# A change to a kernel

A Trainium2 kernel in raw Bass. Each change is traced through the code before it is run; then its result is given, and at the end why.

## The inputs

From the reference program:

~~~python
D_MODEL = 2048
BATCH = 1
SEQ = 256
DEPTH = 1
HG_HEADS = 8
HG_KDIM = 128
HG_VDIM = 128
HG_QF = HG_HEADS * HG_KDIM
HG_WIDTH = HG_HEADS * HG_VDIM
HG_CHUNK = 64
AT_HEADS = 16
AT_KV_HEADS = 2
AT_HEAD_DIM = 64
AT_GROUP = AT_HEADS // AT_KV_HEADS
AT_WIDTH = AT_HEADS * AT_HEAD_DIM
AT_KV_WIDTH = AT_KV_HEADS * AT_HEAD_DIM
WINDOW = 128
BLOCK = 128
D_FF = 4 * D_MODEL
EPS = 1e-6
SPLIT_SIZES = (HG_QF, HG_QF, HG_WIDTH, HG_WIDTH, AT_WIDTH, AT_KV_WIDTH, AT_KV_WIDTH, D_MODEL, D_MODEL)
D_IN = sum(SPLIT_SIZES)
N_DIFF_HEADS = 8
DIFF_QK_DIM = 64
DIFF_V_DIM = 2 * DIFF_QK_DIM
N_DSA_HEADS = 8
DSA_HEAD_DIM = 128
N_IDX_HEADS = 16
IDX_DIM = 64
INDEX_TOPK = 256
D_FF_2 = ((8 * D_MODEL // 3 + 255) // 256) * 256
ROPE_THETA = 500000.0
ROPE_FRACTION = 4
Q_BLOCK = 128
ADA_CHUNKS = 6
RMS_EPS = 1e-6
DIFF_Q = N_DIFF_HEADS * 2 * DIFF_QK_DIM
DIFF_K = N_DIFF_HEADS * 2 * DIFF_QK_DIM
DIFF_V = N_DIFF_HEADS * DIFF_V_DIM
DSA_Q = N_DSA_HEADS * DSA_HEAD_DIM
IDX_K = IDX_DIM
def setup_inputs(seed=0):
    out = dict(first_inputs(seed))
    for name, value in second_inputs(seed + 1).items():
        if name != "x":
            out[name + "_2"] = value
    return out
def setup_inputs(seed=0):
    import zlib
    import numpy as np
    out = dict(_drawn_inputs(seed))
    spreads = {}
    factors = {'q_norm': 3.48,
     'k_norm': 3.366,
     'sinks': 6.792,
     'g_attn_pre_2': 3.259,
     'g_attn_post_2': 4.676,
     'g_ffn_pre_2': 3.479,
     'g_ffn_post_2': 4.841,
     'lambda_q1_2': 64.0,
     'lambda_k1_2': 200.0,
     'lambda_q2_2': 4.103,
     'g_diff_sub_2': 5.543}
    for name, (base, spread) in spreads.items():
        noise = np.random.default_rng([zlib.crc32(name.encode()), seed]).standard_normal(out[name].shape)
        drawn = base * np.exp(spread * noise) if base else spread * noise
        out[name] = __import__('jax').numpy.asarray(drawn.astype(out[name].dtype))
    for name, factor in factors.items():
        out[name] = (out[name] * factor).astype(out[name].dtype)
    return out
~~~

## The kernel

This version passes the check below. Parts that the changes do not touch are left out, as marked.

~~~python
from contextlib import ExitStack
import numpy as np
import concourse.bass as bass
from concourse import mybir
F32 = mybir.dt.float32
F32R = mybir.dt.float32r
I32 = mybir.dt.int32
ACT = mybir.ActivationFunctionType
ALU = mybir.AluOpType
AX = mybir.AxisListType
P = 128
T = 256
D = 2048
ND = D // P
# ... lines 15 to 21 left out
Z_HQ, Z_HF, Z_HI, Z_HG, Z_AQ, Z_AK, Z_AV, Z_AK_RAW, Z_MIX = 0, 8, 16, 24, 32, 40, 42, 43, 32
Z_DQ, Z_DK, Z_DV, Z_SQ, Z_SK, Z_SV, Z_IQ, Z_IKW, Z_IK, Z_FF2 = 0, 8, 16, 24, 32, 33, 34, 42, 43, 32
C_NMIX, C_NFFN, C_GAPRE, C_GAPOST, C_GFPRE, C_GFPOST, C_C, C_LB, C_HG, C_GD, C_QN, C_KN = (
    0, 16, 32, 48, 64, 80, 96, 112, 120, 121, 122, 123)
NCOL = 124
HALF = 1024
KT_PANEL = 4
class Layer:
    def __init__(self, before, steps, wide=None):
# ... lines 31 to 70 left out
RAW_SLOTS = 4
PANEL_INC = 64
N_VECTORS = 14
N_SMALL = 10
def build(nc, x, norm_mix, w_in, lb_logits, hg_norm, q_norm, k_norm, sinks, w_hg_out, w_at_out,
# ... lines 76 to 84 left out
    with ctx:
# ... lines 86 to 92 left out
        turned_r = at("turned_r", [P, 2, P], F32, 96)
# ... lines 94 to 97 left out
        xin = at("xin", [P, 2, D], F32, 124)
        xn = at("xn", [P, 2, D], F32, 140)
# ... lines 100 to 102 left out
        te = at("te", [P, 4, T], F32, 172)
# ... lines 104 to 118 left out
        ident = at("ident", [P, P], F32, 199)
# ... lines 120 to 125 left out
        ones = at("ones", [P, P], F32, 200)
        rstd = at("rstd", [P, 2, T], F32, 200.5)
# ... lines 128 to 130 left out
        cols = at("cols", [P, NCOL + 96], F32, 203.5)
# ... lines 132 to 142 left out
        eps = sm_cols[:, 32:33]
# ... lines 144 to 151 left out
        x_sum, x_root = sm_cols[:, 60:62], sm_cols[:, 62:64]
# ... lines 153 to 180 left out
        gs = at("gs", [P, 2, 512], F32, 168)
# ... lines 182 to 196 left out
        ps = ctx.enter_context(nc.psum_tensor("ps", [P, 8, 512], F32))
        sems = {}
        def sem(name):
            if name not in sems:
                sems[name] = ctx.enter_context(nc.semaphore(name))
            return sems[name]
        raw_loaded = [sem(f"raw_loaded{i}") for i in range(RAW_SLOTS)]
        wh_ready, wl_ready, half_used = sem("wh_ready"), sem("wl_ready"), sem("half_used")
        tile_done, half_copied, tile_summed = sem("tile_done"), sem("half_copied"), sem("tile_summed")
        ada_loaded = [sem(f"ada_loaded{i}") for i in range(4)]
# ... lines 207 to 213 stand in the diff
            return v[:, k0:k0 + (kt or v.shape[1]), :]
        win, win2 = kview(w_in), kview(w_in_2)
        G_HG, G_AT = 5376, 5376 + D
        @block.sync
        def _(sp):
            slots = raw[:].rearrange("p s (k n) -> p s k n", k=KT_PANEL)
            def load(p, slot, parts):
                sp.wait_ge(wl_ready, 2 * p + 2)
                for n, (c0, width, src) in enumerate(parts):
                    inc = 16 if n < len(parts) - 1 else PANEL_INC - 16 * n
# ... lines 224 to 231 stand in the diff
                sp.dma_start(dst, src).then_inc(signal, 16)
            def small_arrays():
                small(rows1[:], b_ada_2[0].rearrange("(r p) -> r p", p=P), vectors_loaded)
                for c, v in ((C_NFFN, norm_ffn), (C_GAPRE, g_attn_pre_2),
# ... lines 236 to 238 left out
                    small(rows2[c:c + r.shape[0], :], r, vectors_loaded)
                for h in range(2):
                    small(rows2[C_QN:C_QN + 1, 64 * h:64 * h + 64], q_norm, vectors_loaded)
# ... lines 242 to 250 left out
                sp.dma_start(hmask[:], k_hmask).then_inc(sem("masks_loaded"), 16)
                sp.dma_start(scan1[:], k_scan).then_inc(sem("masks_loaded"), 16)
                assert list(loads.values()) == [N_VECTORS, N_SMALL], loads
            for i in range(0, 5):
                for s in range(2):
# ... lines 256 to 261 stand in the diff
            whg, wat = kview(w_hg_out), kview(w_at_out)
            for s in range(8):
                c0 = (G_HG, G_AT)[s % 2] + 512 * (s // 2)
                for k in range(4):
                    load(LG.panel + 4 * s + k, k, [(0, 512, ks(win, k)[:, :, c0:c0 + 512])])
            for q in range(4):
                for i, w in enumerate((whg, wat)):
# ... lines 269 to 321 left out
            for q in range(4):
                sp.wait_ge(sem("row_updated"), 8 + q + 1)
                sp.dma_start(out[0, 0:P, 512 * q:512 * q + 512], x_back[:, 0, 512 * q:512 * q + 512]
                             ).then_inc(sem("out_stored"), 16)
            sp.wait_ge(sem("out_stored"), 128)
# ... lines 327 to 358 left out
        def bank(t, n):
            return 4 * (t % 2) + n
        @block.tensor
        def _(pe):
            def step(p, dp, t, dt, tiles, rhs, panels=4, split=None, after={}):
                pe.wait_ge(tile_summed, 4 * (t + dt) + 4)
# ... lines 365 to 386 left out
            def across(a, p, panels, b, lhs, split=None, after={}, apart=0):
# ... lines 388 to 406 left out
                for h in range(last + 1 - apart):
# ... lines 408 to 410 left out
                    if h in after:
                        after[h]()
# ... lines 413 to 418 left out
            def from_hs(n, k):
                return hs[:, k, :]
# ... lines 421 to 427 stand in the diff
                                          start=True, stop=True)
                mm.then_inc(sem("norm_summed"), 1)
            def out_turn(q):
                pe.wait_ge(across_summed, 2 * q + 2)
                for i in range(2):
                    for a in range(2):
                        k = 4 * q + 2 * i + a
                        for t in range(2):
                            mm = nc.tensor.transpose(ps[:, (4, 6, 0, 2)[q] + i, a * T + t * P:a * T + (t + 1) * P],
                                                     x_rows[:, t, k * P:(k + 1) * P], ident[:])
                    mm.then_inc(sem("rows_turned"), 1)
            def rows_turn(f, j, tokens=(0, 1)):
                src, b = (a_rows, f_rows)[f], 4 * f + j % 4
                if j >= 4:
                    pe.wait_ge(sem("hs_value"), ND * f + 2 * (j - 4) + 2)
# ... lines 443 to 466 left out
            def pair_spreads(ns, banks, part=None):
                pe.wait_ge(sem("set_inverted"), PN_SETS.index(ns) + 1)
                for i, n in enumerate(ns):
                    if part is not None and n not in part:
                        continue
                    if i >= len(banks):
                        pe.wait_ge(sem("pair_normed"), n - len(banks) + 1)
                    for a in range(2):
                        c = P * (pair_norms[n][2] + a)
                        mm = nc.tensor.matmul(ps[:, banks[i % len(banks)], a * T:(a + 1) * T],
# ... lines 477 to 493 stand in the diff
                nc.tensor.transpose(ps[:, 4, P:P + NCOL], rows2[:], ident[0:NCOL, 0:NCOL]
# ... lines 495 to 506 stand in the diff
            for s in range(2, 4):
                step(4 * s, 0, s, 0, FULL, from_hs)
            for d in range(2):
                pe.wait_ge(tile_summed, 20 + 4 * d)
                across(d, 16 + 4 * d, 4, 4 * d, normed_part)
            for s in range(6, 10):
                if s < 8:
                    pe.wait_ge(sem("v_ready"), 2 * s - 10)
                step(4 * s, 0, s - 2, 0, FULL, from_hs)
            def query_sums():
                pe.wait_ge(tile_summed, 4 * 9 + 4)
# ... lines 518 to 534 left out
            def hg_states(h):
# ... lines 536 to 538 left out
                else:
                    pe.wait_ge(sem("v_ready"), 4)
# ... lines 541 to 593 left out
            def swa_mix(u):
                g, heads = unit_heads(u)
                pe.wait_ge(sem("v_ready"), 5)
                pe.wait_ge(SWA["pt_ready"], 2 * (u + 1))
                for j, m in enumerate(heads):
                    dst = ps[half(m), 6, 0:T]
# ... lines 600 to 605 left out
            def heads_of_first(n):
# ... lines 607 to 623 left out
                if n == 25:
                    pe.wait_ge(sem("v_ready"), 5)
# ... lines 626 to 636 left out
            for s in range(8):
                if s < 2:
                    pe.wait_ge(tile_summed, 4 * LY.step + 4 + 4 * s)
                else:
                    pe.wait_ge(sem("gate_copied"), 2 * s - 2)
                across(2 + s, LG.panel + 4 * s, 4, (2, 0)[s % 2], normed_part,
                       after={h: heads_of_first_after(8 * s + h) for h in range(8)})
# ... lines 644 to 659 left out
            for q in range(4):
                if q == 1:
                    pe.wait_ge(sem("gate_copied"), 16)
                if q >= 2:
                    pe.wait_ge(sem("hs_lo"), ND * FILL_MIXED + 4 * q - 4)
# ... lines 665 to 671 left out
            for d in range(4):
                if d in (0, 2):
                    pe.wait_ge(sem("hs_lo"), ND * FILL_MIXED + (12, 16)[d // 2])
                across(18 + d, L4.panel + 4 * d, 4, (4, 6, 0, 2)[d], mixed_part,
                       split=(sem("hs_lo"), ND * FILL_MIXED) if d == 0 else None,
                       after={2: out_turn_after(d - 1) if d else mixed_turn_after(3)})
            def ffn_chunk(c):
                t = LF1.step + 4 * c
                for s in range(4):
                    if s < 2:
                        pe.wait_ge(across_summed, 8 * c + 4 + 4 * s)
# ... lines 683 to 689 stand in the diff
                pe.wait_ge(tile_summed, 4 * (t + 4) + 4)
                for d in range(4):
                    if d == 2:
                        pe.wait_ge(tile_summed, 4 * (t + 4) + 8)
# ... lines 694 to 698 left out
            def index_prepare():
                pe.wait_ge(tile_summed, 4 * L8B.step + 8)
# ... lines 701 to 707 left out
            def index_scores(i):
                if i == 0:
                    pe.wait_ge(sem("rope_done"), 6)
                    pe.wait_ge(sem("v_ready"), 7)
# ... lines 712 to 766 left out
            def diff_mix(u):
                pe.wait_ge(DIFF["pt_ready"], u + 1)
                pe.wait_ge(sem("v_ready"), 9 if u < 4 else 11)
# ... lines 770 to 800 left out
            step(L7.panel, 0, L7.step, 0, FULL, from_hs, split=(sem("hs_lo"), ND * FILL_A),
                 after={h: turn_after(0, 3 + h) for h in range(5)})
            step(L7.panel + 4, 0, L7.step + 1, 0, FULL, from_hs)
            step(L7.panel + 8, 0, L7.step + 2, 0, FULL[:2] + [(2 * P, 80)], from_hs)
            def narrow_step(i):
                p = L7N.panel + 4 * i
                if i == 0:
                    pe.wait_ge(tile_summed, 4 * L8B.step + 4)
# ... lines 809 to 836 left out
            for d in range(2):
                pe.wait_ge(sem("proj_copied"), 22 + 2 * d)
                across(38 + d, L7V.panel + 4 * d, 4, 2 * d, values_part,
                       after={h: heads_after(72 + 8 * d + h) for h in range(8)})
            pe.wait_ge(sem("hs_lo"), ND * FILL_ATT + 8)
            for s in range(4):
                if s < 2:
                    pe.wait_ge(sem("v_ready"), 9 + 2 * s)
                else:
                    pe.wait_ge(across_copied, 2 * s - 2)
                across(40 + s, L8A.panel + 2 * s, 2, 2 * (s % 2), dsa_part,
                       after={h: heads_after(88 + 4 * s + h) for h in range(4)})
            for s in range(4):
# ... lines 850 to 853 left out
                across(44 + s, L8B.panel + 2 * s, 2, 2 * s, diff_part,
                       split=(sem("hs_lo"), ND * FILL_ATT + 8) if s == 0 else None, apart=4 if s == 3 else 0)
            rows_turns(1)
            ff2_lo = sem("ff2_lo")
            for c in range(3):
# ... lines 859 to 861 left out
                for s in range(steps):
# ... lines 863 to 870 left out
                    step(up + 4 * s, 0, t + s, 0, FULL, from_hs, split=(sem("hs_lo"), ND * FILL_F) if first else None,
                         after={h: turn_after(1, 3 + h) for h in range(5)} if first else {})
                pe.wait_ge(tile_summed, 4 * (t + steps) + 4)
                for d in range(4):
                    if d == 2:
                        pe.wait_ge(tile_summed, 4 * (t + steps) + 8)
# ... lines 877 to 879 left out
        def _(act):
            def feed(h, dp):
# ... lines 882 to 888 stand in the diff
                                     ).then_inc(wh_ready, 1)
                at_half = h + 2 * dp - 4
# ... lines 891 to 912 left out
            def copy_halves(t, dt, p_end, dp, widths=(P, P, P, P)):
                last = len(widths) - 1
                for n, m in enumerate(widths):
# ... lines 916 to 919 left out
                    act.wait_ge(tile_summed, 4 * (t + dt) + n + 5)
                    nc.scalar.activation(te[0:m, n, :], ps[0:m, bank(t, n), T:2 * T], ACT.Copy
                                         ).then_inc(half_copied, 1 if n < 3 and n < last else 4 - n)
# ... lines 923 to 953 left out
            def hs_high(f, j):
                for k in (2 * j, 2 * j + 1):
                    act.wait_ge(sem("hs_value"), ND * f + k + 1)
                    nc.scalar.activation(hs[:, k, 0:T], ts[:, k % 4, :], ACT.Copy).then_inc(sem("hs_hi"), 1)
# ... lines 958 to 972 left out
            def pair_roots(ns, b):
# ... lines 974 to 976 left out
                nc.scalar.activation(rstd[0:20, 1, :], ps[0:20, b, 0:T], ACT.Sqrt, bias=eps[0:20, :],
                                     scale=1.0 / 64).then_inc(sem("set_rooted"), 1)
# ... lines 979 to 995 stand in the diff
                    k = 2 * j + a
                    nc.scalar.activation(hs[:, k, 0:T], ps[:, 4 + j % 4, a * T:(a + 1) * T], ACT.Copy,
                                         scale=cols[:, C_NMIX + k:C_NMIX + k + 1]).then_inc(sem("hs_hi"), 1)
            act.wait_ge(sem("cols_ready"), 1)
# ... lines 1000 to 1002 left out
            def setup_funcs():
                act.wait_ge(sem("setup_values"), 1)
                nc.scalar.activation(csil, cols[:, C_C:C_C + ND], ACT.Silu).then_inc(sem("setup_funcs"), 1)
                nc.scalar.activation(lbc, lbc, ACT.Exp).then_inc(sem("setup_funcs"), 1)
                nc.scalar.activation(lame, lamd, ACT.Exp).then_inc(sem("setup_funcs"), 1)
            def trig_table(w):
# ... lines 1009 to 1012 left out
                nc.scalar.activation(trig[:, w, 0, :], trig[:, w, 0, :], ACT.Sin, bias=half_pi, scale=-1.0
                                     ).then_inc(sem("trig_made"), 1)
            for s in range(2):
                for h in range(8):
# ... lines 1017 to 1023 stand in the diff
                        nc.scalar.activation(bada, ps[:, 4, 0:96], ACT.Copy).then_inc(sem("cols_ready"), 1)
                        act.dma_start(dup[:], k_dup).then_inc(sem("masks_loaded"), 16)
# ... lines 1026 to 1037 left out
            def hg_values(d):
                for i in range(2):
                    if i == 0:
                        act.wait_ge(across_done, d + 1)
# ... lines 1042 to 1049 stand in the diff
                hg_values(d)
            def hg_exps(lo, n, shifted):
                b = slice(lo % 4, lo % 4 + n)
                act.wait_ge(sem("hg_shifted"), shifted)
                nc.scalar.activation(eb[:, b, :], ea[:, b, :], ACT.Exp, scale=-1.0).then_inc(sem("hg_exp"), 1)
                nc.scalar.activation(ec[:, b, :], cum[:, lo:lo + n, :], ACT.Exp).then_inc(sem("hg_exp"), 1)
                nc.scalar.activation(ea[:, b, :], ea[:, b, :], ACT.Exp).then_inc(sem("hg_exp"), 1)
                nc.scalar.activation(ed[:, b, :], ed[:, b, :], ACT.Exp, scale=-1.0).then_inc(sem("hg_exp"), 1)
            def func(t0, fn, steps):
                act.wait_ge(tile_summed, 4 * steps + 8)
                nc.scalar.activation(z[:, t0:t0 + 8, :], z[:, t0:t0 + 8, :], fn).then_inc(sem("hg_func"), 1)
            for s in range(6, 11):
                for h in range(8):
# ... lines 1063 to 1080 left out
                    if (s, h) == (10, 1):
                        act.wait_ge(tile_summed, 4 * 7 + 12)
# ... lines 1083 to 1093 left out
            def keys_out(t0, n, count, b):
                act.wait_ge(sem("keys_doubled"), count)
                nc.scalar.activation(z[:, t0:t0 + n, :], ps[:, b, 0:n * T].rearrange("p (a t) -> p a t", a=n),
                                     ACT.Copy).then_inc(sem("keys_ready"), 1)
            def hg_token(h):
# ... lines 1099 to 1101 left out
                nc.scalar.activation(tok[:, h % 2, :, :], ps[:, 4, 0:T].rearrange("p (a c) -> p a c", a=2),
                                     ACT.Copy).then_inc(sem("hg_tok"), 1)
# ... lines 1104 to 1121 left out
            def swa_high(u):
                act.wait_ge(sem("ohg_lo"), 8)
                act.wait_ge(SWA["mixed"], 2 * (u + 1))
                nc.scalar.activation(oat[:, u, 0:T], ps[:, 6, 0:T], ACT.Copy).then_inc(SWA["out_hi"], 1)
            def heads_of_first(n):
# ... lines 1127 to 1139 left out
                if n == 24:
                    act.wait_ge(sem("v_turned"), 1)
                    nc.scalar.activation(vt1[:], ps[:, 7, 0:2 * P].rearrange("p (a c) -> p a c", a=2), ACT.Copy
                                         ).then_inc(sem("v_ready"), 1)
                if n == 28:
                    for h in range(8):
                        act.wait_ge(sem("hg_gated"), h // 2 + 1)
                        nc.scalar.activation(ohg[:, h, 0:T], z[:, Z_HI + h, :], ACT.Copy).then_inc(sem("ohg_hi"), 1)
# ... lines 1148 to 1153 left out
            def gates_out(s):
                if s:
                    act.wait_ge(sem("gate_stored"), 16 * s)
                for i in range(2):
                    if i == 0:
# ... lines 1159 to 1165 stand in the diff
            def gates_back(q):
                act.wait_ge(sem("gate_stored"), 128 if q else 32)
                if q:
# ... lines 1169 to 1202 left out
            def hidden(c):
                for s in range(4):
                    p, t = LF1.panel + 4 * s, LF1.step + 4 * c + s
                    for h in range(8):
                        feed(2 * p + h + 4, 32 * c)
                        if (c, s) == (0, 0):
                            if h == 1:
                                row_squares(R_OUT, x_rows, 3, across_summed, 6, junk=unused_out)
                            if h == 2:
# ... lines 1212 to 1218 stand in the diff
                    for n in range(4):
                        act.wait_ge(sem("ff_value"), 16 * c + 4 * s + n + 1)
                        nc.scalar.activation(ff[:, 4 * s + n, 0:T], ts[:, n, :], ACT.Copy
# ... lines 1222 to 1249 left out
            def rope_roll(r):
                t0, n, w = ropes[r]
                act.wait_ge(sem("rolled_clear"), 1)
                if r < 4:
                    act.wait_ge(tile_summed, 4 * (L7.step + r // 2) + 12)
                elif r == 4:
                    act.wait_ge(tile_summed, 4 * L8B.step + 8)
# ... lines 1257 to 1291 left out
            def diff_pt(u):
# ... lines 1293 to 1296 left out
                nc.scalar.activation(pt1[:, u % 2, :], ps[:, 6, 0:3 * P], ACT.Copy).then_inc(DIFF["pt_ready"], 1)
# ... lines 1298 to 1304 left out
            def heads_of_second(n):
                if n == 25:
# ... lines 1307 to 1309 left out
                                         ).then_inc(sem("v_ready"), 1)
                    nc.scalar.activation(iw, ps[:, 6, 2 * P:2 * P + 32].rearrange("p (a c) -> p a c", a=2), ACT.Copy,
                                         scale=1.0 / 32).then_inc(sem("v_ready"), 1)
# ... lines 1313 to 1324 left out
                    act.wait_ge(sem("hs_lo"), ND * FILL_ATT + 8)
# ... lines 1326 to 1390 left out
                                         ).then_inc(sem("v_ready"), 1)
# ... lines 1392 to 1431 left out
            def gated(p, t, u):
# ... lines 1433 to 1440 left out
                for n in range(2):
                    act.wait_ge(sem("ff2_value"), u[0] + u[1] + n + 1)
                    nc.scalar.activation(ff[:, u[1] + n, 0:T], ts[:, 2 + n, :], ACT.Copy).then_inc(sem("ff2_hi"), 1)
# ... lines 1444 to 1478 left out
        def _(dve):
            chain = [0]
            def link(ins):
                chain[0] += 1
                ins.then_inc(sem("dve_chain"), 1)
                dve.wait_ge(sem("dve_chain"), chain[0])
                return ins
# ... lines 1486 to 1499 left out
            def ada_add(chunk, k):
# ... lines 1501 to 1504 left out
                else:
                    dve.wait_ge(ada_used, 16 * chunk + k + 4)
                    ins = nc.vector.scalar_tensor_tensor(out=ada_acc[:], in0=ada_ring[k % 4], scalar=csil[:, k:k + 1],
                                                         in1=ada_acc[:], op0=ALU.mult, op1=ALU.add)
                ins.then_inc(ada_used, 1)
            def ada_fold(chunk):
# ... lines 1511 to 1514 left out
                nc.vector.tensor_reduce(ada_part[:].rearrange("p i j -> p j i"),
                                        ada_turned[:].rearrange("p (j i c) -> p j i c", i=4, c=32), AX.X, ALU.add
                                        ).then_inc(ada_folded, 1)
            def ada_close(chunk):
                dve.wait_ge(ada_back, 64 * (chunk + 1))
                sums = mod[:, 8 * chunk:8 * chunk + 8]
                link(nc.vector.tensor_reduce(sums, ada_quarters[:].rearrange("p r j -> p j r"), AX.X, ALU.add))
                nc.vector.tensor_tensor(sums, sums, bada[:, 8 * chunk:8 * chunk + 8], ALU.add).then_inc(ada_read, 1)
            def total(t, dt, n, dst, m=P, inc=1):
# ... lines 1524 to 1529 stand in the diff
                for k in range(4 * q, 4 * q + 4):
                    dve.wait_ge(sem("hs_hi"), ND * FILL_FFN + k + 1)
                    nc.vector.scalar_tensor_tensor(
                        out=hs[:, k, T:2 * T], in0=ps[:, (4, 5, 6, 7, 0, 1, 2, 3)[k // 2], k % 2 * T:k % 2 * T + T],
                        scalar=cols[:, C_NFFN + k:C_NFFN + k + 1], in1=hs[:, k, 0:T],
                        op0=ALU.mult, op1=ALU.subtract).then_inc(sem("hs_lo"), 1)
# ... lines 1536 to 1546 left out
            def hs_low(fill, j):
                for k in (2 * j, 2 * j + 1):
                    dve.wait_ge(sem("hs_hi"), ND * fill + k + 1)
                    nc.vector.tensor_tensor(hs[:, k, T:2 * T], ts[:, k % 4, :], hs[:, k, 0:T], ALU.subtract
                                            ).then_inc(sem("hs_lo"), 1)
            def row_add(a, p_end, b, dst, src, d, r):
# ... lines 1553 to 1557 left out
                nc.vector.tensor_tensor(dst[:, r, c], src[:, r, c], ps[:, b + r, :], ALU.add).then_inc(across_summed, 1)
# ... lines 1559 to 1565 left out
            def rows_reduce(i, squares, tokens=slice(0, 2)):
                dve.wait_ge(sem("row_squared"), squares)
                nc.vector.tensor_reduce(row_sum[i][:, tokens], row_sq[i].rearrange("p (r d) -> p r d", r=2)[:, tokens, :],
                                        AX.X, ALU.add).then_inc(sem("row_reduced"), 1)
# ... lines 1570 to 1573 left out
            FILLS = [(R_A, x_rows, a_rows, a1, mod[:, 0:ND], FILL_A), (R_F, x_back, f_rows, a2, mod[:, 48:48 + ND], FILL_F)]
            def rows_normed(f, q, r):
                i, src, dst, _, _, _ = FILLS[f]
# ... lines 1577 to 1579 left out
            def rows_value(f, j):
                _, _, _, gain, shift, fill = FILLS[f]
                dve.wait_ge(sem("rows_turned"), 8 * f + j + 9)
                for k in (2 * j, 2 * j + 1):
                    if k >= 4:
                        dve.wait_ge(sem("hs_lo"), ND * fill + k - 3)
# ... lines 1586 to 1624 left out
            nc.vector.memset(ones[:], 1.0).then_inc(sem("consts_set"), 1)
            nc.vector.memset(eps, EPS).then_inc(sem("consts_set"), 1)
            nc.vector.memset(half_pi, float(np.pi / 2)).then_inc(sem("consts_set"), 1)
            nc.vector.memset(m8[:, 0, 0:2], 0.0).then_inc(wl_ready, 2 * RAW_SLOTS)
            nc.vector.memset(m8[:, 0, 2:4], 0.0).then_inc(half_used, WH_SLOTS)
# ... lines 1630 to 1642 stand in the diff
                    k = 2 * j + a
# ... lines 1644 to 1657 stand in the diff
                dve.wait_ge(small_loaded, 16 * N_SMALL)
                dve.wait_ge(sem("cols_ready"), 3)
                link(nc.vector.tensor_tensor(lbc, cols[:, C_LB:C_LB + 8], cols[:, C_LB:C_LB + 8], ALU.subtract))
                link(nc.vector.tensor_tensor(lam_in[:, 0, :], lam_in[:, 0, :], lam_in[:, 1, :], ALU.mult))
                link(nc.vector.tensor_tensor(lam_in[:, 1, :], lam_in[:, 2, :], lam_in[:, 3, :], ALU.mult))
                link(nc.vector.tensor_reduce(lamd, lam_in[:, 0:2, :], AX.X, ALU.add))
                link(nc.vector.tensor_scalar(gdiff, feat(C_GD), 1.0 - lam_init, None, ALU.mult))
# ... lines 1665 to 1681 left out
            def angles(w):
                if w:
                    dve.wait_ge(sem("angle_ready"), 1)
                link(nc.vector.tensor_copy(ang[:], posi[:]))
                link(nc.vector.tensor_scalar(ang[:], ang[:], invf[:, w:w + 1], None, ALU.mult))
                link(nc.vector.tensor_scalar(rnd[:], ang[:], float(1 / two_pi), magic, ALU.mult, ALU.add))
                link(nc.vector.tensor_scalar(rnd[:], rnd[:], -magic, None, ALU.add))
                for c in parts:
                    link(nc.vector.scalar_tensor_tensor(out=ang[:], in0=rnd[:], scalar=-c, in1=ang[:],
                                                        op0=ALU.mult, op1=ALU.add))
                if w:
                    dve.wait_ge(sem("trig_made"), 3)
# ... lines 1694 to 1706 stand in the diff
                        setup_second()
                    if s == 1 and h in (1, 5):
                        angles(h // 4)
# ... lines 1710 to 1733 left out
            def hg_products(h):
                for dst, src in ((ed, Z_HF), (eb, Z_HF), (ea, Z_HQ), (ec, Z_HQ)):
                    if dst is ec:
                        dve.wait_ge(sem("hg_decay"), max(1, h - 2))
                    nc.vector.tensor_tensor(dst[:, h % 4, :], dst[:, h % 4, :], z[:, src + h, :], ALU.mult
                                            ).then_inc(sem("hg_prepared"), 1)
# ... lines 1740 to 1747 stand in the diff
                        for j in range(8):
                            f = z[:, Z_HF + j, :]
                            nc.vector.tensor_scalar(f, f, omlb[:, j:j + 1], lbc[:, j:j + 1], ALU.mult, ALU.add
                                                    ).then_inc(sem("hg_forget"), 1)
                    if (s, h) == (7, 2):
                        dve.wait_ge(sem("hg_func"), 3)
                        k8 = z[:, Z_HF:Z_HF + 8, :]
                        nc.vector.tensor_scalar(k8, k8, -1.0, 1.0, ALU.mult, ALU.add).then_inc(sem("hg_key"), 1)
# ... lines 1756 to 1769 left out
                    if (s, h) == (9, 0):
                        link(nc.vector.memset(factors[:].bitcast(F32), 0.0))
# ... lines 1772 to 1779 stand in the diff
                    dve.wait_ge(sem("hg_mixed"), h - 1)
                nc.vector.copy_predicated(att[:, h % 2, :], hmask[:], ps[:, 5, 0:T]).then_inc(sem("hg_att"), 1)
            def hg_advance(h):
                dve.wait_ge(sem("hg_kv"), 2 * h + 2)
                for c in range(3):
# ... lines 1785 to 1787 left out
                    else:
                        dve.wait_ge(sem("hg_state"), 3 * h + c)
                        ins = nc.vector.scalar_tensor_tensor(
# ... lines 1791 to 1889 left out
            def mixed_low(q):
                for k in range(4 * q, 4 * q + 4):
                    dve.wait_ge(sem("hs_hi"), ND * FILL_MIXED + k // 2 * 2 + 2)
                    nc.vector.tensor_tensor(hs[:, k, T:2 * T],
                                            ps[:, (4, 0)[q % 2] + k % 4 // 2, k % 2 * T:k % 2 * T + T], hs[:, k, 0:T],
                                            ALU.subtract).then_inc(sem("hs_lo"), 1)
# ... lines 1896 to 1916 left out
            def ffn_up(c):
                for s in range(4):
                    p, t = LF1.panel + 4 * s, LF1.step + 4 * c + s
                    u = 4 * s
                    for h in range(8):
# ... lines 1922 to 1924 left out
                        if (c, s, h) == (0, 0, 2):
                            rows_reduce(R_OUT, 8 * R_OUT + 8)
                            rows_invert(R_OUT, 1)
                            for i in range(2):
                                nc.vector.tensor_scalar(turned_r[:, i, :], ident[:], row_root[R_OUT][:, i:i + 1], None,
                                                        ALU.mult).then_inc(sem("row_diagonal"), 1)
# ... lines 1931 to 1945 stand in the diff
                    for n in range(4):
                        dve.wait_ge(sem("ff_hi"), 16 * c + u + n + 1)
# ... lines 1948 to 1988 left out
            def rope_add(r):
                t0, n, _ = ropes[r]
                dve.wait_ge(sem("rope_cos"), r + 1)
                nc.vector.tensor_tensor(z[:, t0:t0 + n, :], z[:, t0:t0 + n, :], ts[:, 2 * (r % 2):2 * (r % 2) + n, :],
                                        ALU.add).then_inc(sem("rope_done"), 1)
            def index_add(i):
                dve.wait_ge(sem("idx_relu"), i + 1)
                for qt in range(2):
                    if i:
                        dve.wait_ge(sem("idx_added"), 2 * i + qt - 1)
                    nc.vector.scalar_tensor_tensor(out=sc[:, QT[qt]], in0=rl[:, i % 4, QT[qt]],
                                                   scalar=iw[:, qt, i:i + 1], in1=sc[:, QT[qt]],
                                                   op0=ALU.mult, op1=ALU.add).then_inc(sem("idx_added"), 1)
# ... lines 2002 to 2068 left out
                                            ).then_inc(sem("hs_lo"), 1)
# ... lines 2070 to 2084 left out
                    dve.wait_ge(sem("v_ready"), 7)
# ... lines 2086 to 2276 left out
~~~

## The check

Each version is built for the chip and then run in the instruction-level simulator with its race detector on. The run must end, and the outputs must be finite and agree with the reference within bounds. A version can fail by a data race, a semaphore race, a deadlock, NaN or inf, wrong values, a read of memory that it has not written, or a refusal by the build. The simulator fills memory that was never written with NaN and refuses most reads of bytes that still belong to an earlier tile.

## Change 1, to the kernel above

~~~diff
--- before.py
+++ after.py
@@ -207,7 +207,7 @@
         across_done, across_copied, across_summed = sem("across_done"), sem("across_copied"), sem("across_summed")
         ada_used, ada_folded, ada_read = sem("ada_used"), sem("ada_folded"), sem("ada_read")
         ada_spilled, ada_back = sem("ada_spilled"), sem("ada_back")
-        vectors_loaded, small_loaded, x_loaded = sem("vectors_loaded"), sem("small_loaded"), [sem("x_loaded0"), sem("x_loaded1")]
+        vectors_loaded, small_loaded, x_loaded = sem("vectors_loaded"), sem("small_loaded"), [sem(f"x_loaded{q}") for q in range(4)]
         block = ctx.enter_context(nc.Block())
         def kview(w, k0=0, kt=None):
             v = w[0].rearrange("(k p) n -> p k n", p=P)
@@ -224,8 +224,6 @@
                     sp.dma_start(slots[:, slot, :, c0:c0 + width], src).then_inc(raw_loaded[slot], inc)
             def ks(v, k):
                 return v[:, KT_PANEL * k:KT_PANEL * (k + 1)]
-            for t in range(2):
-                sp.dma_start(xin[:, t, :], x[0, t * P:(t + 1) * P, :]).then_inc(x_loaded[t], 16)
             loads = {vectors_loaded: 0, small_loaded: 0}
             def small(dst, src, signal=small_loaded):
                 loads[signal] += 1
@@ -256,6 +254,10 @@
                     if (i, s) == (0, 1):
                         small_arrays()
                     for k in range(4):
+                        if (i, s, k) == (0, 0, 0):
+                            sp.dma_start(slots[:, 0, 0:2, :], win[:, 0:2, 0:512]).then_inc(sem("first_loaded"), 16)
+                            sp.dma_start(slots[:, 0, 2:4, :], win[:, 2:4, 0:512]).then_inc(raw_loaded[0], PANEL_INC)
+                            continue
                         load(8 * i + 4 * s + k, k, [(0, 512, win[:, 4 * k:4 * k + 4, bass.ds(1024 * i + 512 * s, 512)])])
             for k in range(4):
                 load(40 + k, k, [(0, 256, ks(win, k)[:, :, 5120:5376])])
@@ -421,7 +423,7 @@
             def ff_part(k, c0):
                 return ff[:, k, c0:c0 + P]
             def factors_across():
-                pe.wait_ge(sem("row_diagonal"), 2)
+                pe.wait_ge(sem("row_diagonal"), 4)
                 pe.wait_ge(sem("hs_lo"), ND * FILL_FFN + 12)
                 for i in range(2):
                     mm = nc.tensor.matmul(ps[:, bank(LF1.step + 1, 0), i * P:(i + 1) * P], ones[:], turned_r[:, i, :],
@@ -477,17 +479,24 @@
                                               spread[:, c:c + P], factors[:], start=True, stop=True)
                     mm.then_inc(sem("pair_spread"), 1)
             def first_turn(j):
-                pe.wait_ge(sem("x_normed"), 2 * (j // 2) + 2)
+                pe.wait_ge(x_loaded[j // 2], 16)
                 if j >= 4:
                     pe.wait_ge(sem("hs_lo"), 2 * (j - 4) + 2)
                 for a in range(2):
                     for t in range(2):
                         mm = nc.tensor.transpose(ps[:, 4 + j % 4, a * T + t * P:a * T + (t + 1) * P],
-                                                 xn[:, t, (2 * j + a) * P:(2 * j + a + 1) * P], ident[:])
+                                                 xin[:, t, (2 * j + a) * P:(2 * j + a + 1) * P], ident[:])
                 mm.then_inc(sem("xn_turned"), 1)
             def first_turn_after(j):
                 return lambda: first_turn(j)
+            def factors_of_x():
+                pe.wait_ge(sem("row_diagonal"), 2)
+                pe.wait_ge(sem("hs_lo"), 12)
+                for i in range(2):
+                    mm = nc.tensor.matmul(ps[:, 5, i * P:(i + 1) * P], ones[:], turned_r[:, i, :], start=True, stop=True)
+                mm.then_inc(sem("norm_summed"), 1)
             def vectors_turn():
+                factors_of_x()
                 pe.wait_ge(vectors_loaded, 16 * N_VECTORS)
                 pe.wait_ge(sem("hs_lo"), 10)
                 nc.tensor.transpose(ps[:, 4, 0:96], rows1[:], ident[0:96, 0:96])
@@ -495,12 +504,13 @@
                                     ).then_inc(sem("vectors_turned"), 1)
             pe.wait_ge(sem("ident_loaded"), 32)
             nc.tensor.transpose(ps[:, 3, 0:ND], rows2[0:ND, :], ident[0:ND, 0:ND]).then_inc(sem("vectors_turned"), 1)
-            for j in range(4):
-                first_turn(j)
+            first_turn(0)
+            first_turn(1)
             step(0, 0, 0, 0, FULL, from_hs, split=(sem("hs_lo"), 0),
-                 after=dict([(h, first_turn_after(4 + h)) for h in range(4)] + [(5, vectors_turn)]))
+                 after=dict([(h, first_turn_after(2 + h)) for h in range(6)] + [(6, vectors_turn)]))
             pe.wait_ge(sem("hs_lo"), ND)
             pe.wait_ge(sem("cols_ready"), 3)
+            pe.wait_ge(sem("rooted"), 1)
             step(4, 0, 1, 0, FULL, from_hs)
             def normed_part(k, c0):
                 return hs[:, k, c0:c0 + P]
@@ -683,7 +693,7 @@
                     if (c, s) == (0, 0):
                         pe.wait_ge(sem("hs_lo"), ND * FILL_FFN + 8)
                     if (c, s) == (0, 1):
-                        pe.wait_ge(sem("rooted"), 1)
+                        pe.wait_ge(sem("rooted"), 2)
                     step(LF1.panel + 4 * s, 32 * c, t + s, 0, FULL, from_hs,
                          split=(sem("hs_lo"), ND * FILL_FFN) if (c, s) == (0, 0) else None,
                          after={1: out_turn_after(3), 4: factors_across} if (c, s) == (0, 0) else {})
@@ -882,7 +892,9 @@
                 if h >= N_HALVES:
                     return
                 slot, q = (h // 2) % RAW_SLOTS, h % 2
-                if q == 0:
+                if h == 0:
+                    act.wait_ge(sem("first_loaded"), 16)
+                elif q == 0 or h == 1:
                     act.wait_ge(raw_loaded[slot], PANEL_INC * (h // 8 + 1) + PANEL_INC // 4 * dp)
                 act.wait_ge(half_used, h + 2 * dp + 1)
                 nc.scalar.activation(wh[:, h % WH_SLOTS, :], raw[:, slot, HALF * q:HALF * (q + 1)], ACT.Copy
@@ -979,17 +991,22 @@
             act.dma_start(ident[:], k_ident).then_inc(sem("ident_loaded"), 16)
             act.dma_start(rows2[C_NMIX:C_NMIX + ND, :], norm_mix.rearrange("a (r p) -> (a r) p", p=P)
                           ).then_inc(sem("ident_loaded"), 16)
+            x_tokens = x[0].rearrange("(t p) d -> p t d", t=2)
+            for q in range(4):
+                act.dma_start(xin[:, :, 512 * q:512 * q + 512], x_tokens[:, :, 512 * q:512 * q + 512]
+                              ).then_inc(x_loaded[q], 16)
             act.wait_ge(sem("consts_set"), 3)
             nc.scalar.activation(m8[:, 1, 4:5], eps, ACT.Sqrt)
-            for t in range(2):
-                act.wait_ge(x_loaded[t], 16)
+            act.wait_ge(sem("vectors_turned"), 1)
+            nc.scalar.activation(cols[:, 0:ND], ps[:, 3, 0:ND], ACT.Copy).then_inc(sem("cols_ready"), 1)
+            def x_square(t):
+                for q in range(4):
+                    act.wait_ge(x_loaded[q], 16)
                 nc.scalar.activation(xn[:, t, :], xin[:, t, :], ACT.Square, accum_out=x_sum[:, t:t + 1]
                                      ).then_inc(sem("x_squared"), 1)
-                if t == 0:
-                    act.wait_ge(sem("vectors_turned"), 1)
-                    nc.scalar.activation(cols[:, 0:ND], ps[:, 3, 0:ND], ACT.Copy).then_inc(sem("cols_ready"), 1)
-            act.wait_ge(sem("x_squared"), 2)
-            nc.scalar.activation(x_root, x_sum, ACT.Sqrt, bias=eps, scale=1.0 / D).then_inc(sem("x_rooted"), 1)
+                if t:
+                    act.wait_ge(sem("x_squared"), 2)
+                    nc.scalar.activation(x_root, x_sum, ACT.Sqrt, bias=eps, scale=1.0 / D).then_inc(sem("x_rooted"), 1)
             def first_high(j):
                 act.wait_ge(sem("xn_turned"), j + 1)
                 for a in range(2):
@@ -1017,7 +1034,11 @@
                     feed(8 * s + h + 4, 0)
                     if s == 0 and h < 4:
                         first_high(4 + h)
+                    if s == 0 and h in (4, 5):
+                        x_square(h - 4)
                     if (s, h) == (0, 6):
+                        act.wait_ge(sem("norm_summed"), 1)
+                        nc.scalar.activation(rstd[:, 0, :], ps[:, 5, 0:T], ACT.Copy).then_inc(sem("rooted"), 1)
                         act.wait_ge(sem("vectors_turned"), 2)
                         nc.scalar.activation(cols[:, ND:NCOL], ps[:, 4, P + ND:P + NCOL], ACT.Copy
                                              ).then_inc(sem("cols_ready"), 1)
@@ -1042,8 +1063,9 @@
                     else:
                         act.wait_ge(half_used, 8 * (5 + d) + 4)
                     nc.scalar.activation(z[:, Z_HI + 4 * d:Z_HI + 4 * d + 4, i * P:(i + 1) * P],
-                                         ps[:, 4 * d + i, :].rearrange("p (h c) -> p h c", h=4), ACT.Copy
-                                         ).then_inc(sem("v_ready"), 1)
+                                         ps[:, 4 * d + i, :].rearrange("p (h c) -> p h c", h=4), ACT.Copy,
+                                         scale=x_root[:, i:i + 1]).then_inc(sem("v_ready"), 1)
+            act.wait_ge(sem("x_rooted"), 2)
             for d in range(2):
                 for h in range(8):
                     feed(32 + 8 * d + h + 4, 0)
@@ -1159,7 +1181,7 @@
                         act.wait_ge(across_done, s + 3)
                     else:
                         act.wait_ge(half_used, 2 * (LG.panel + 4 * s) + 12)
-                    nc.scalar.activation(gs[:, i, :], ps[:, (2, 0)[s % 2] + i, :], ACT.Copy
+                    nc.scalar.activation(gs[:, i, :], ps[:, (2, 0)[s % 2] + i, :], ACT.Copy, scale=x_root[:, i:i + 1]
                                          ).then_inc(sem("gate_copied"), 1)
                 act.wait_ge(sem("gate_copied"), 2 * s + 2)
                 act.dma_start(gate_spill[s], gs[:].rearrange("p i c -> p (i c)")).then_inc(sem("gate_stored"), 16)
@@ -1212,7 +1234,7 @@
                                 ffn_high(3)
                                 row_roots(R_OUT, 1)
                             if h == 5:
-                                act.wait_ge(sem("norm_summed"), 1)
+                                act.wait_ge(sem("norm_summed"), 2)
                                 nc.scalar.activation(rstd[:, 0, :], ps[:, bank(LF1.step + 1, 0), 0:T], ACT.Copy
                                                      ).then_inc(sem("rooted"), 1)
                     copy_halves(t, 0, p + 4, 32 * c)
@@ -1524,6 +1546,16 @@
                 dve.wait_ge(half_copied, 4 * (t + dt) + n + 1)
                 nc.vector.tensor_tensor(dst, ps[0:m, bank(t, n), 0:T], te[0:m, n, :], ALU.add
                                         ).then_inc(tile_summed, inc)
+            def totals_of_x(t, tiles):
+                for n, dst in enumerate(tiles):
+                    dve.wait_ge(half_copied, 4 * t + n + 1)
+                    nc.vector.tensor_tensor(dst, ps[:, bank(t, n), 0:T], te[:, n, :], ALU.add).then_inc(sem("dve_part"), 1)
+                if t == 0:
+                    dve.wait_ge(sem("rooted"), 1)
+                for n, dst in enumerate(tiles):
+                    dve.wait_ge(sem("dve_part"), 4 * t + n + 1)
+                    nc.vector.tensor_tensor(dst, dst, rstd[:, 0, :], ALU.mult
+                                            ).then_inc(tile_summed, 1 if n < len(tiles) - 1 else 4 - n)
             def summed(t, dt, n):
                 dve.wait_ge(tile_summed, 4 * (t + dt) + n + 9)
             def ffn_low(q):
@@ -1630,13 +1662,13 @@
             nc.vector.memset(m8[:, 0, 4:6], 0.0).then_inc(tile_summed, 8)
             nc.vector.memset(m8[:, 0, 6:8], 0.0).then_inc(ada_used, 4)
             nc.vector.memset(m8[:, 1, 0:2], 0.0).then_inc(ada_folded, 1)
-            dve.wait_ge(sem("x_rooted"), 1)
-            link(nc.vector.reciprocal(x_root, x_root))
-            def first_normed(q):
-                c = slice(512 * q, 512 * q + 512)
-                for t in range(2):
-                    nc.vector.tensor_scalar(xn[:, t, c], xin[:, t, c], x_root[:, t:t + 1], None, ALU.mult
-                                            ).then_inc(sem("x_normed"), 1)
+            def x_invert():
+                dve.wait_ge(sem("x_rooted"), 1)
+                nc.vector.reciprocal(x_root, x_root).then_inc(sem("x_rooted"), 1)
+                dve.wait_ge(sem("x_rooted"), 2)
+                for i in range(2):
+                    nc.vector.tensor_scalar(turned_r[:, i, :], ident[:], x_root[:, i:i + 1], None, ALU.mult
+                                            ).then_inc(sem("row_diagonal"), 1)
             def first_low(j):
                 dve.wait_ge(sem("hs_hi"), 2 * j + 2)
                 for a in range(2):
@@ -1644,14 +1676,8 @@
                     nc.vector.scalar_tensor_tensor(out=hs[:, k, T:2 * T], in0=ps[:, 4 + j % 4, a * T:(a + 1) * T],
                                                    scalar=cols[:, C_NMIX + k:C_NMIX + k + 1], in1=hs[:, k, 0:T],
                                                    op0=ALU.mult, op1=ALU.subtract).then_inc(sem("hs_lo"), 1)
-            first_normed(0)
-            first_normed(1)
             for h in range(4):
                 feed(h, 0)
-                if h == 2:
-                    first_normed(2)
-                if h == 3:
-                    first_normed(3)
                 first_low(h)
             lam_init = 0.8 - 0.6 * float(np.exp(-0.3 * 0))
             def setup_first():
@@ -1694,13 +1720,14 @@
                 nc.vector.tensor_scalar(red[:], ang[:], 3.1415925, -3.1415925, ALU.min, ALU.max
                                         ).then_inc(sem("angle_ready"), 1)
             def to_z(i, s, t):
-                for n in range(4):
-                    total(t, 2 * i, n, z[:, 8 * i + 4 * s + n, :])
+                totals_of_x(t + 2 * i, [z[:, 8 * i + 4 * s + n, :] for n in range(4)])
             for s in range(2):
                 for h in range(8):
                     feed(8 * s + h + 4, 0)
                     if s == 0 and h < 4:
                         first_low(4 + h)
+                    if (s, h) == (0, 5):
+                        x_invert()
                     if (s, h) == (1, 0):
                         setup_first()
                     if (s, h) == (1, 2):
@@ -1740,8 +1767,7 @@
             for s in range(6, 11):
                 for h in range(8):
                     if (s, h) == (10, 5):
-                        total(8, 0, 0, z[:, Z_AK_RAW, :])
-                        total(8, 0, 1, z[:, Z_AV, :], inc=3)
+                        totals_of_x(8, [z[:, Z_AK_RAW, :], z[:, Z_AV, :]])
                     feed(8 * s + h + 4, 0)
                     if (s, h) == (6, 3):
                         dve.wait_ge(sem("hg_func"), 1)
@@ -1772,8 +1798,7 @@
                     if (s, h) == (10, 4):
                         pair_invert(PN_Q)
                 if s < 10:
-                    for n in range(4):
-                        total(s - 2, 0, n, z[:, 4 * s + n, :])
+                    totals_of_x(s - 2, [z[:, 4 * s + n, :] for n in range(4)])
             def hg_mask(h):
                 dve.wait_ge(sem("hg_scored"), h + 1)
                 if h >= 2:
@@ -1931,15 +1956,15 @@
                         if (c, s, h) == (0, 0, 3):
                             ffn_low(3)
                         if (c, s, h) == (0, 0, 6):
-                            dve.wait_ge(sem("rooted"), 1)
+                            dve.wait_ge(sem("rooted"), 2)
                     for n in range(4):
                         total(t, 0, n, ts[:, n, :])
                     for n in range(4):
                         summed(t, 0, n)
                         nc.vector.tensor_tensor(ts[:, n, :], ts[:, n, :], rstd[:, 0, :], ALU.mult
-                                                ).then_inc(sem("ff_normed"), 1)
+                                                ).then_inc(sem("dve_part"), 1)
                     for n in range(4):
-                        dve.wait_ge(sem("ff_normed"), 16 * c + u + n + 1)
+                        dve.wait_ge(sem("dve_part"), 34 + 16 * c + u + n + 1)
                         nc.vector.scalar_tensor_tensor(out=ts[:, n, :], in0=ts[:, n, :], scalar=0.0,
                                                        in1=ts[:, n, :], op0=ALU.max, op1=ALU.mult
                                                        ).then_inc(sem("ff_value"), 1)
~~~

### Trace

1. The hunks in order.
- `x_loaded` becomes four semaphores. SP drops the two x loads.
- Panel 0 comes in two DMAs, on `first_loaded` and `raw_loaded[0]`.
- `factors_across` waits `row_diagonal` 4.
- `first_turn` reads `xin`. New `factors_of_x` writes bank 5, and turns 2 to 7 move into step 0.
- PE waits `rooted` 1 before step 1 and 2 in the FFN.
- ACT `feed` gets special cases for h 0 and 1.
- ACT issues the x loads. Squares and root move to (0,4) and (0,5), and a copy to `rstd[:,0,:]` is added at (0,6).
- `hg_values` and `gates_out` gain `scale=x_root[:, i:i+1]`. `norm_summed` goes to 2 in the FFN.
- DVE gains `totals_of_x` and `x_invert`, and loses `first_normed`. `ff_normed` becomes `dve_part` with offset 34.

2. Is panel 0 complete for each reader? Half 0 is `raw[:, 0, 0:1024]`, two k rows of 512, exactly `slots[:, 0, 0:2, :]`, and ACT waits `first_loaded` 16. Half 1 is rows 2:4, and `h == 1` waits `raw_loaded[0]` 64, which that DMA alone supplies. Half 8 waits 128 from panel 4, whose load waits `wl_ready` 10, after the first two low halves beyond the initial 8. The skipped `wl_ready` 2 was met by the memset of 8. DVE's feed lines are left out; a wait on `wh_ready` would carry both loads.

3. Does x arrive right? `x_tokens` puts token t*128+p at partition p, row t, and quarter q holds columns 512q onward. `first_turn(j)` reads columns 256j to 256j+255, inside quarter j//2: j=0 and 1 use quarter 0, j=7 quarter 3. One semaphore per DMA, each awaited at 16, leaves no mixing of increments.

4. Can the interleaved turns stall? Turns 0 and 1 come first, then turn 2+h after half h. ACT's pre-loop feeding is left out, but DVE shows `feed(h)`, `first_low(h)` for h 0 to 3. `first_low(2)` needs turn 2, behind half 0, which needs only feature pair 0. Half 2 needs turn 2, already issued. Turn 4 follows half 2 and needs `hs_lo` 2. Turn 7 follows half 5 and needs `hs_lo` 8; half 7 needs turn 7. ACT at h=3 asks for turn 7, hence half 5, whose weights were fed at h=1. Every chain points backward.

5. Can the statistic stall? ACT (0,5) squares token row 1, waits `x_squared` 2 and roots. DVE (0,5) waits `x_rooted` 1, inverts, waits 2, and raises `row_diagonal` to 2. After half 6 PE waits that and `hs_lo` 12. Half 6 needs turn 6 and feed 6, both issued earlier. ACT at (0,6) feeds half 10 before waiting `norm_summed` 1. That feed may need up to half 6 used with a small ring, and half 6 precedes `vectors_turn`. No loop appears.

6. Is bank 5 free? It held j=1 and j=5; `hs_lo` 12 comes after both of j=5's DVE reads, and each of those waited for ACT's. ACT reads bank 5 after `norm_summed`. PE's next writes go to bank 4, and step 1, on banks 4 to 7, waits `rooted` 1 and `cols_ready` 3. The bank × quadrant rule of the Trainium skill's PSUM page is kept. Bank 3 held the norm columns; ACT copies them before any `hs_hi`, so step 0 cannot write there early.

7. Do DVE's operands exist? `ident` is awaited by PE at `ident_loaded` 32, then carried through `xn_turned` and `hs_hi`. `ones` is an early DVE memset followed by `row_diagonal` increments later in DVE's order; ACT's `consts_set` 3 also precedes. `turned_r` is fully written, two 128-column blocks. The FFN rewrite follows PE's read by way of `rooted` 1.

8. Is the algebra sound? `ones.T @ diag(x_root[:,i])` puts token i*128+c's factor at column c on all partitions, matching z's token axis. Projections are linear in x*g, so scaling afterwards is equal. Steps 0 to 8 use `totals_of_x`. `across` outputs have tokens on partitions, so `x_root[:, i:i+1]` fits value panels and all eight gate groups. `ACT.Copy` with a [P,1] scale already appears in `first_high`. eps enters the root unchanged.

9. Do the counts hold? `dve_part` gains 4 for each of t 0 to 7 and 2 for t=8. At t=0 it waits 1 to 4, at t=4 17 to 20, at t=8 33 and 34. The FFN starts at 35. `tile_summed` gains 1,1,1,1, or 1 and 3 for t=8, as before. `to_z` passes `t + 2*i`; the parity of 2i is even, so banks and the `half_copied` threshold agree with the old `total(t, 2*i, ...)`. Each in-place multiply waits for its own sum, as the VectorE page's warning about same-engine reads requires. `te` is reused only after `tile_summed`, later than its read.

10. Is `x_rooted` raced by its two incrementers? DVE's increment comes only after its wait for ACT's, so value 2 has one meaning. ACT waits 2 before `hg_values`, and gates follow. `row_diagonal` 2 then 4 and `norm_summed` 1 then 2 are likewise ordered.

11. Does `rstd[:,0,:]` survive until t=8? The printed `pair_roots` writes only row 1, at `rstd[0:20, 1, :]`. The FFN copy writes row 0 much later, after `norm_summed` 2. `x_root` sits in its own columns 62:64.

12. What of lifetimes? `xin` and `xn` now live until x_square(1), past the last turn. A hidden reuse of 124 to 156 KiB guarded by `hs_lo` alone would race, as would an early tenant of `turned_r` at 96. Those allocations and writers are left out. DVE writes from (0,5) on, z included, follow `x_rooted`. The small arrays could already load beside the old x tiles at the start. A hidden wait on the removed `x_normed` is equally unseen.

13. Weighing. No printed line fails. The riskiest new access is PE's factor write into bank 5, closed by `pe.wait_ge(sem("hs_lo"), 12)` before it and `rooted` 1 after it. The remaining risk is unseen memory sharing with the longer-lived `xin`, `xn` and `turned_r`. The forecast is a pass.

Verdict before the run: it passes the check (chance of passing: 75 in 100).

### Result

The version passed the check. It also gave the right result on a Trainium2 chip.

## Why change 1 passed

A near version failed with a data race:

~~~text
PsumBankConflict: PSUM bank conflict (core 0): DVE READ(ps) and the earlier Activation READ(ps) both use PSUM bank 0, partitions 0-31, and nothing orders them: the earlier instruction is Activation instruction #77 and engine DVE is only synchronized with Activation instructions through #76.
Prior Instruction I-15645 : ACT Activation wait:S[tile_summed]>=13 out=[dt.float32@te_63_set:[[1024, 128], [1, 256]]] in=[dt.float32@ps_set+256:[[4096, 128], [1, 256]], 0, 1, 0] func=ActivationFunctionType.Copy  update:S[half_copied]++1
[cut]
~~~

From that version to this one:

~~~diff
--- before.py
+++ after.py
@@ -1721,5 +1721,5 @@
                                         ).then_inc(sem("angle_ready"), 1)
             def to_z(i, s, t):
-                totals_of_x(t, [z[:, 8 * i + 4 * s + n, :] for n in range(4)])
+                totals_of_x(t + 2 * i, [z[:, 8 * i + 4 * s + n, :] for n in range(4)])
             for s in range(2):
                 for h in range(8):
~~~

The easiest place to break was the wait rewritten in `to_z`. `totals_of_x` waits `half_copied` at `4 * t + n + 1`, so its `t` must be the global step number. The old line was `total(t, 2 * i, n, ...)`, and the passing line hands over `t + 2 * i`. The bank is the same either way, because `bank` uses `t % 2`; the `half_copied` and `dve_part` thresholds and the `t == 0` test do depend on `2 * i`, and the `half_copied` one is what the message exposes.

The near version passed bare `t`. At i=1, s=0 (taking `t` as 0 or 1 with `s`; the calls are left out), DVE waits for 1 instead of 9, a value met in step 0, and reads `ps[:, bank(t, n), 0:T]` in bank 0. ACT's copy in the message waits `tile_summed` 13, which is `4 * (t + dt) + n + 5` for step 2, n=0. It reads bank 0 from column 256 and then raises `half_copied` to 9. That is the signal the near version did not wait for, hence DVE being synchronized only through #76.

Two reads collide as well: the message says so, and the Trainium skill's PSUM page gives the same rule for two engines on one bank and quadrant. The same short wait would also let DVE sum stale `te` (not run to that point).

The trace in hindsight. The forecast was right. Step 9 decided it: it set the `half_copied` threshold and bank parity of `t + 2*i` beside the old call, which is exactly where the near version failed. Its counts recompute: 34 `dve_part` increments before the FFN, waits of 17 to 20 at t=4.

Step 1 is false in "turns 2 to 7 move into step 0": turns 4 to 7 were already there through `first_turn_after(4 + h)`; only 2 and 3 move in, and the others shift two halves later. Nothing later rests on it.

Steps 2 and 4 leaned on left-out feed and ordering lines, and step 12 left the sharing of `xin`, `xn` and `turned_r` open. The pass settles those doubts for the simulator, and the stated correct chip run agrees.

To carry over. When a helper that took a step and an offset is replaced by one that takes a single step, recompute the semaphore threshold on the second outer trip: a bank index taken modulo 2 can stay right while the wait becomes one that was met long before.
